# A change to a kernel

A Trainium2 kernel in Tile. Each change is traced through the code before it is run; then its result is given, and at the end why.

## The inputs

From the reference program:

~~~python
D_MODEL = 1024
BATCH = 1
SEQ = 1024
DEPTH = 2
GRID_W = 64
CTX_LEN = 256
HEAD_DIM = 64
A_HEADS = 8
A_KV_HEADS = 2
B_HEADS = 8
NB_KH_MAX = 8
NB_KW = 16
C_HEADS = 16
C_KV_HEADS = 2
C_WINDOW = 128
Q_BLOCK = 128
D_FF = 2816
CONV_W = 3
ROPE_THETA = 10000.0
LN_EPS = 1e-5
RMS_EPS = 1e-6
NEG = -1e30
DN_ALPHA = (2 * DEPTH) ** 0.25
DN_BETA = (8 * DEPTH) ** -0.25
N_EVEN = (DEPTH + 1) // 2
N_ODD = DEPTH // 2
A_Q = A_HEADS * HEAD_DIM
A_KV = A_KV_HEADS * HEAD_DIM
B_W = B_HEADS * HEAD_DIM
EVEN_IN = A_Q + 2 * A_KV + 3 * B_W
EVEN_MIX = A_Q + B_W
C_Q = C_HEADS * HEAD_DIM
C_KV = C_KV_HEADS * HEAD_DIM
ODD_IN = C_Q + 2 * C_KV
ODD_MIX = C_Q
kernel_name = 'hybrid_dit_gqa_natten_swa_convffn'
_drawn_inputs = setup_inputs
def setup_inputs(seed: int = 0) -> dict:
    key = jax.random.key(seed)
    ks = jax.random.split(key, 24)
    nrm = jax.random.normal
    f32 = jnp.float32
    return {
        'x': nrm(ks[0], (BATCH, SEQ, D_MODEL), f32),
        'c': nrm(ks[1], (BATCH, D_MODEL), f32),
        'ctx': nrm(ks[2], (BATCH, CTX_LEN, D_MODEL), f32),
        'c_ctx': nrm(ks[3], (D_MODEL,), f32),
        'ada_w': nrm(ks[4], (DEPTH, D_MODEL, 6 * D_MODEL), f32) * (0.5 * D_MODEL ** -0.5),
        'ada_b': nrm(ks[5], (DEPTH, 6 * D_MODEL), f32) * 0.02,
        'ln_g': 1.0 + 0.02 * nrm(ks[6], (DEPTH, 2, D_MODEL), f32),
        'ln_b': 0.02 * nrm(ks[7], (DEPTH, 2, D_MODEL), f32),
        'ev_w_in': nrm(ks[8], (N_EVEN, D_MODEL, EVEN_IN), f32) * D_MODEL ** -0.5,
        'ev_w_out': nrm(ks[9], (N_EVEN, EVEN_MIX, D_MODEL), f32) * (EVEN_MIX ** -0.5 * DN_BETA),
        'ev_q_gain': 1.0 + 0.02 * nrm(ks[10], (N_EVEN, HEAD_DIM), f32),
        'ev_k_gain': 1.0 + 0.02 * nrm(ks[11], (N_EVEN, HEAD_DIM), f32),
        'ev_rpb': 0.5 * nrm(ks[12], (N_EVEN, B_HEADS, 2 * NB_KH_MAX - 1, 2 * NB_KW - 1), f32),
        'od_w_in': nrm(ks[13], (N_ODD, D_MODEL, ODD_IN), f32) * D_MODEL ** -0.5,
        'od_w_out': nrm(ks[14], (N_ODD, ODD_MIX, D_MODEL), f32) * (ODD_MIX ** -0.5 * DN_BETA),
        'od_sink': nrm(ks[15], (N_ODD, C_HEADS), f32),
        'ffn_w_up': nrm(ks[16], (DEPTH, D_MODEL, 2 * D_FF), f32) * D_MODEL ** -0.5,
        'ffn_conv_w': nrm(ks[17], (DEPTH, CONV_W, 2 * D_FF), f32) * CONV_W ** -0.5,
        'ffn_conv_b': 0.02 * nrm(ks[18], (DEPTH, 2 * D_FF), f32),
        'ffn_w_down': nrm(ks[19], (DEPTH, D_FF, D_MODEL), f32) * (D_FF ** -0.5 * DN_BETA),
    }
def setup_inputs(seed=0):
    import zlib
    import numpy as np
    out = dict(_drawn_inputs(seed))
    spreads = {}
    factors = {'ctx': 5.948,
     'ada_b': 6.028,
     'ev_q_gain': 8.0,
     'ev_k_gain': 8.0,
     'ev_rpb': 42.631,
     'od_sink': 42.365,
     'ffn_conv_b': 8.0}
    for name, (base, spread) in spreads.items():
        noise = np.random.default_rng([zlib.crc32(name.encode()), seed]).standard_normal(out[name].shape)
        drawn = base * np.exp(spread * noise) if base else spread * noise
        out[name] = __import__('jax').numpy.asarray(drawn.astype(out[name].dtype))
    for name, factor in factors.items():
        out[name] = (out[name] * factor).astype(out[name].dtype)
    return out
~~~

## The kernel

This version passes the check below. Parts that the changes do not touch are left out, as marked.

~~~python
import math
from contextlib import ExitStack
import concourse.bass as bass
import concourse.tile as tile
from concourse import mybir
from concourse.masks import make_identity
from concourse._compat import with_exitstack
F = mybir.dt.float32
R = mybir.dt.float32r
AF = mybir.ActivationFunctionType
ALU = mybir.AluOpType
AX = mybir.AxisListType
PSUM = bass.MemoryType.PSUM
D = 1024
KT = 8
NLAT = 8
# ... lines 17 to 28 left out
def f32(ap):
    return ap.bitcast(F)
class Kern:
    def __init__(self, ctx, tc, io, upto=99, dbg=None):
        self.ctx, self.tc, self.nc, self.io = ctx, tc, tc.nc, io
        self.upto, self.dbg = upto, dbg or {}
        self.n = 0
# ... lines 36 to 38 left out
    def pool(self, name, bufs=1, side=None, space=None):
# ... lines 40 to 42 left out
        return self.tc.tile_pool(
            name=self.nm(name), bufs=bufs, side=side, reuse_waits="tile", **kw
        )
    def t(self, pool, shape, tag, dt=F, bufs=None):
        kw = {} if bufs is None else {"bufs": bufs}
        return pool.tile(shape, dt, tag=tag, name=self.nm(tag), **kw)
# ... lines 49 to 59 left out
        self.ident = self.t(cst, [128, 128], "ident")
# ... lines 61 to 74 left out
        for nm, sh in (
            ("qA", [4, 128, 2, TALL]), ("kA", [1, 128, 2, TALL]), ("vA", [TALL, 2, HD]),
            ("qB", [4, 128, 2, TALL]), ("kB", [4, 128, 2, TALL]), ("vB", [TALL, 8, HD]),
            ("yT0", [D, TALL]), ("x1", [TLAT, D]), ("x1c", [TCTX, D]),
            ("xnc", [TCTX, D]), ("x2", [TLAT, D]), ("ada", [2, 2, 6, D]), ("adp", [6, 128, D]),
            ("qC0", [4, 128, 2, TLAT]), ("qC1", [4, 128, 2, TLAT]), ("kC", [1, 128, 2, TALL]), ("vC", [TALL, 2, HD]),
# ... lines 81 to 110 left out
    def cols_late(self, tp, ppool, rows, tag, pool=None, bufs=1):
# ... lines 112 to 125 left out
    def cols(self, tp, ppool, rows, tag, pool=None, bufs=1):
# ... lines 127 to 181 left out
    def ada_items(self, tp, bank, jobs, W=256, nraw=1, nacc=2):
# ... lines 183 to 254 left out
        ps = bank()
# ... lines 256 to 278 left out
        ps = bank()
# ... lines 280 to 286 left out
    def mod_cols(self, tp, pp, lg, lb, mods, tag):
        nc = self.nc
        rows = [self.row128(lg), self.row128(lb)]
# ... lines 290 to 303 left out
    def stats(self, st, s6):
        nc = self.nc
        mv = self.t(st, [128, 2], "mv", bufs=3)
        nc.vector.bn_aggr(mv, s6.rearrange("p a b -> p (a b)"))
        rs = self.t(st, [128, 1], "rs", bufs=3)
        nc.gpsimd.tensor_scalar(rs, mv[:, 1:2], LN_EPS, 1.0, ALU.add, ALU.mult)
        nc.gpsimd.tensor_tensor(rs, rs, self.mhalf[:, :1], ALU.pow)
        return mv, rs
    def ln(self, st, z, s6, both):
        nc = self.nc
        mv, rs = self.stats(st, s6)
        n = 512 if both else D
        if both:
            nm = self.t(st, [128, 1], "nm")
# ... lines 318 to 322 left out
    def build_hT(self, st, pp, xn, ab, hi, lo, bufs=2, tags=("tr", "tr"), eng=None,
                 qs=(0, 1)):
        nc = self.nc
        for q in qs:
            ps = self.t(pp, [128, 512], tags[q]).rearrange("p (j t) -> p j t", j=4)
            for j in range(4):
                k = 4 * q + j
                nc.tensor.transpose(
                    ps[:, j, :], xn[:, k * 128 : (k + 1) * 128], self.ident
                )
            sg = self.t(st, [128, 4, 128], "hst", bufs=bufs)
            for j in range(4):
                k = 4 * q + j
                nc.scalar.activation(
                    sg[:, j, :], ps[:, j, :], AF.Identity,
                    bias=ab[:, 1, k : k + 1], scale=ab[:, 0, k : k + 1],
                )
            h, l, s = hi[:, 4 * q : 4 * q + 4], lo[:, 4 * q : 4 * q + 4], sg
            nc.vector.tensor_copy(h, s)
            (eng or nc.gpsimd).tensor_sub(l, s, f32(h))
    def mm3(self, ps, lh, ll, rh, rl, first, last):
        nc = self.nc
        nc.tensor.matmul(ps, lh, rh, start=first, stop=False)
        nc.tensor.matmul(ps, lh, rl, start=False, stop=False)
        nc.tensor.matmul(ps, ll, rh, start=False, stop=last)
    def prod_tok(self, pp, hT, t, ws, n):
        hi, lo, o = hT(t)
        ps = self.t(pp, [128, 512], "mm")
# ... lines 351 to 388 left out
    def hi_lo(self, st, ps, m, n, tag, scale=None):
# ... lines 390 to 399 left out
    def put_T(self, st, pp, src, nh, dst, t, scale=None):
        nc = self.nc
        m = nh // 2
        ps = self.t(pp, [128, 4, 128], "tr")
# ... lines 404 to 413 left out
    def l0_project(self):
# ... lines 415 to 417 left out
        H = [
# ... lines 419 to 423 left out
        xs = io["x"].rearrange("(r s c) d -> s r c d", r=16, s=8, c=8)
# ... lines 425 to 443 left out
        st = e1.enter_context(self.pool("st"))
# ... lines 445 to 452 left out
        def group(i, k):
# ... lines 454 to 459 left out
            nc.scalar.activation(
                sg[:, :n], ps[:, :n], AF.Identity,
                bias=m0[:, 0, k, v : v + 1], scale=m0[:, 1, k, v : v + 1],
            )
            hi = H[i][0][:, k].rearrange("p (j t) -> p j t", t=128)
            lo = H[i][1][:, k].rearrange("p (j t) -> p j t", t=128)
# ... lines 466 to 476 left out
        for nm, g in (("q", gq), ("k", gk)):
# ... lines 478 to 537 left out
        late = []
# ... lines 539 to 666 left out
    def smax1(self, sp, P, n, negm, nsink=None):
# ... lines 668 to 677 left out
    def pipeline(self, slices):
        fifo, late, pend = [], [], []
# ... lines 680 to 684 left out
        def take(pop, chunk, keep):
            flush(keep)
            n = 0
            while fifo and pop > 0:
# ... lines 689 to 691 left out
                w, first, last, bank = fifo.pop(0)
# ... lines 693 to 726 left out
    def pv4_banks(self, tp, pt, O, P, cols, vv, vts, dst, sp, queue):
        nc = self.nc
        m = len(cols)
        def bank(i):
# ... lines 731 to 739 left out
            def late():
                for a in range(2):
                    nc.tensor.matmul(
                        O[a * HD : (a + 1) * HD], vv[:, vts[i], :],
                        pT[:, a * 256 : (a + 1) * 256], start=(i == 0), stop=(i == m - 1),
                        skip_group_check=True,
                    )
                if i == m - 1:
                    y = self.t(sp, [128, 2, 128], "y", bufs=3)
                    nc.scalar.copy(y.rearrange("p a b -> p (a b)"), O)
                    queue.dma_start(dst, y)
            return late
        return [(1, i == 0, i == m - 1, lambda i=i: bank(i)) for i in range(m)]
    def pv2_banks(self, tp, pt, box, o, po, P, cols, v_of, vts, first, last, done):
        nc = self.nc
        m = len(cols)
        def bank(i):
# ... lines 757 to 767 left out
            def late():
                if i == 0 and first:
                    box["O"] = self.t(po, [128, 512], "pv")
                O = box["O"][:, o : o + 128]
                for x in range(n):
                    for a in range(2):
                        s = 2 * x + a
                        nc.tensor.matmul(
                            O[a * HD : (a + 1) * HD], v_of(a, vts[i + x]),
                            pT[:, s * 128 : (s + 1) * 128],
                            start=(i + x == 0), stop=(i + x == m - 1),
                            skip_group_check=True,
                        )
                if i + 2 >= m and last:
                    done()
# ... lines 783 to 789 left out
    def attn_ab(self):
        with ExitStack() as es:
            Pp = es.enter_context(self.pool("aP", bufs=8, side="right"))
            tp = es.enter_context(self.pool("aT", bufs=9, side="right"))
            sp = es.enter_context(self.pool("asm", bufs=2, side="right"))
# ... lines 795 to 800 left out
            sb, first, bias = self.slices_b(pools, es, eb)
# ... lines 802 to 808 left out
    def groups_a(self, pools):
        nc, d = self.nc, self.d
        Pp, tp, sp, ps, pt, po = pools
        kp, qp = self.ak, self.aq
        if True:
            kvs, qb = {}, {}
            def group(kv, t, first):
# ... lines 816 to 828 left out
                def ctx_part():
                    kk = kvs[kv][0]
                    qs = qb[kv, t - t % 2]
# ... lines 832 to 852 left out
                def lat_part(j):
                    kk = kvs[kv][0]
                    qs = qb[kv, t - t % 2]
# ... lines 856 to 898 left out
    def slices_b(self, pools, es, eb):
        nc, d, io = self.nc, self.d, self.io
        Pp, tp, sp, ps, pt, po = pools
# ... lines 902 to 935 left out
        def bias(j, a):
# ... lines 937 to 946 left out
        def unit(j, gs, box):
            kk, qs = hd[j]["k"], hd[j]["q"]
# ... lines 949 to 969 left out
            lo, hi = max(g - 1, 0), min(g + 2, NLAT)
# ... lines 971 to 988 left out
        def banks(j, gs, box):
# ... lines 990 to 1007 left out
            lo, hi = max(g - 1, 0), min(g + 2, NLAT)
# ... lines 1009 to 1083 left out
    def out_project(self, w_out, yT, order, xsrc, gate_of, finish, st, wx, pp,
# ... lines 1085 to 1100 left out
        for t in order:
# ... lines 1102 to 1120 left out
            s6 = self.t(st, [128, 2, 6], "s6", bufs=3)
# ... lines 1122 to 1146 left out
    def open_h2(self, name, n, side="right", off=0, pad=0):
# ... lines 1148 to 1150 left out
    def l0_out(self, h2l, h2c, pu):
        nc, io, d = self.nc, self.io, self.d
        with ExitStack() as es:
# ... lines 1154 to 1167 left out
            xs = io["x"].rearrange("(r s c) d -> s r c d", r=16, s=8, c=8)
# ... lines 1169 to 1173 left out
            def finish(t, xn):
                if t < NLAT:
                    self.build_B(st, pt, xn, self.m1[0], h2l, t, d["T0"], nc.gpsimd)
                    dst = xd[t]
                else:
                    o = slice((t - 8) * 128, (t - 7) * 128)
                    hi, lo = (v[:, :, o] for v in h2c)
                    self.build_hT(st, pt, xn, self.m1[1], hi, lo, bufs=3)
                    dst = d["x1c"][o, :]
                nc.gpsimd.dma_start(dst, xn)
            def first_up():
                W = self.early = {}
# ... lines 1186 to 1207 left out
    def ctx_up(self, pu, ws, h):
        T = h[0].shape[2]
        ps = self.t(pu, [128, 2, T], "u")
# ... lines 1211 to 1217 left out
    def ffn(self, pu0, h, xsrc, gate_row, norm, W, dT, finish):
        nc, io = self.nc, self.io
        T = h[0].shape[2]
        nt = T // 128
        NP = NF // 2
# ... lines 1223 to 1229 left out
        with ExitStack() as es, self.tc.manual_schedule(engines=every):
# ... lines 1231 to 1235 left out
            pd = es.enter_context(self.pool("fd", space=PSUM))
# ... lines 1237 to 1240 left out
            u, rows, raws, gts, wd, gb, make = W["u"], {}, {}, {}, {}, [], {}
            def row(f):
                rows[f] = self.t(raw, [128, D], "raw")
                nc.sync.dma_start(rows[f], dn[:, f, :])
# ... lines 1245 to 1261 left out
            for f in range(1, NP + 2):
# ... lines 1263 to 1283 left out
                new = []
# ... lines 1285 to 1333 left out
    def build_B(self, st, pp, xn, ab, B, t, dT, queue):
# ... lines 1335 to 1338 left out
        for q in range(2):
# ... lines 1340 to 1346 left out
            for j in range(4):
                k = 4 * q + j
                nc.scalar.activation(
                    s[:, j, :], ps[:, j, :], AF.Identity,
                    bias=ab[:, 1, k : k + 1], scale=ab[:, 0, k : k + 1],
# ... lines 1352 to 1368 left out
    def build_B1(self, st, pp, xn, ab, B, t, dT):
# ... lines 1370 to 1373 left out
        for q in range(2):
# ... lines 1375 to 1381 left out
            for j in range(4):
                k = 4 * q + j
                nc.scalar.activation(
                    s[:, j, :], ps[:, j, :], AF.Identity,
                    bias=ab[:, 1, k : k + 1], scale=ab[:, 0, k : k + 1],
# ... lines 1387 to 1430 left out
    def first_parts(self, l):
        def f():
            W = self.all_parts(self.up_raws(l, 0))
            self.early = (W, self.up_raws(l, 1))
# ... lines 1435 to 1443 left out
    def up_parts(self, raws):
# ... lines 1445 to 1448 left out
        def half(i, v):
# ... lines 1450 to 1481 left out
    def load_T(self, tp, stage, dT, m, off):
        nc = self.nc
        h, lo = (self.at(tp, (4, 512), f"T{m}{x}", o, o) for x, o in (("h", off), ("l", 0)))
        rs = [stage(c) for c in range(2)]
        n, J = dT.shape[2], dT.shape[4]
        part = [(0, 0, n // 2), (1, n // 2, n - 1), (1, n - 1, n)]
        def rows(c, a, b):
            if J == 128 and b == n:
                return self.tlast[m].unsqueeze(1)
            r = rs[c].rearrange("p a k j -> p (a k j)").rearrange(
                "p (t k j) -> p t k j", k=4, j=J
            )
            return r[:, a - c * n // 2 : b - c * n // 2]
# ... lines 1495 to 1503 left out
    def ffn2(self, l, B, hps, T, dT, xsrc, gate_row, view, begin, finish, norm, jobs=(),
# ... lines 1505 to 1507 left out
        NP = NF // 2
        E = mybir.EngineType
        every = {E.PE, E.Activation, E.DVE, E.Pool, E.SP}
        with ExitStack() as es:
# ... lines 1512 to 1546 left out
            def centre(u, f):
                cv = self.t(up, [128, TLAT], "cv", bufs=2)
                nc.scalar.activation(
                    cv, u, AF.Identity, bias=cc[3][:, f : f + 1], scale=cc[1][:, f : f + 1]
                )
                return cv
            def sides(cv, u, f):
                n = TLAT - 1
                for o, i, x in ((1, 0, 0), (0, 1, 2)):
                    nc.vector.scalar_tensor_tensor(
                        cv[:, o : o + n], u[:, i : i + n], cc[x][:, f : f + 1],
                        cv[:, o : o + n], ALU.mult, ALU.add,
                    )
            class conv:
                def __init__(s, ua, ug, p):
                    s.u, s.p = (ua, ug), p
# ... lines 1563 to 1575 left out
            class none:
# ... lines 1577 to 1579 left out
            if pre:
                W = early[0][0]
# ... lines 1582 to 1692 left out
        with ExitStack() as es, self.tc.manual_schedule(engines=every):
            zp = es.enter_context(self.pool("fz"))
            gp[0] = es.enter_context(self.pool("fgs", bufs=2 * last + 2 - len(share[1])))
            pd = es.enter_context(self.pool("fd", space=PSUM))
            z = [self.t(zp, [128, D], f"z{t}") for t in range(NLAT)]
            s6 = [self.t(zp, [128, 2, 6], f"s6{t}") for t in range(NLAT)]
            gate = self.t(zp, [128, D], "gate")
            def mm(i, t, ps):
                w, x = ga[i][t // 4], wd[i]
                c = slice((t % 4) * 128, (t % 4) * 128 + 128)
                self.mm3(ps, w[:, 0, c], w[:, 1, c], x[:, 0], x[:, 1],
                         i % NP == 0, i % NP == NP - 1)
            def add(n, t, tt):
                s = slice(n * 512, (n + 1) * 512)
                nc.vector.tensor_add(z[t][:, s], z[t][:, s], tt)
                nc.vector.bn_stats(s6[t][:, n], z[t][:, s])
            es2 = ExitStack()
            rp[:] = [es2.enter_context(self.pool("fr", bufs=6, side="right"))]
            with ExitStack() as e2:
                tp = e2.enter_context(self.pool("ft", side="right"))
                gb = [self.t(tp, [128, D], f"gb{x}") for x in range(2)]
                def rows(t):
                    nc.sync.dma_start(z[t], xsrc(t))
                def scale(t):
                    nc.vector.tensor_mul(z[t], z[t], gb[0])
                    nc.vector.tensor_add(z[t], z[t], gb[1])
                bank = [self.t(pd, [128, 512], f"d{t}") for t in range(NLAT)]
                side = self.ada_ahead(tp, jobs[10:], nc.gpsimd)
                tts = []
                for i in range(NP):
                    for j in range(4 if i == 0 else i + last, i + last + 1):
                        load(j)
                    if i == 1:
                        for x, row in zip(gb, norm):
                            self.bcast(x, row)
                        self.bcast(gate, gate_row)
                    if 2 <= i < 2 + NLAT:
                        rows(i - 2)
                    for t in range(NLAT):
                        mm(i, t, bank[t])
                        if i == NP - 1:
                            tts.append(self.t(tp, [128, 512], "tt", bufs=NLAT))
                            nc.vector.tensor_mul(tts[t], bank[t], gate[:, :512])
                    if i == 2:
                        for x in gb:
                            nc.vector.tensor_scalar(x, x, ALPHA, None, ALU.mult)
                    if 4 <= i < 4 + NLAT:
                        scale(i - 4)
                    if i:
                        next(side, None)
                bank = [self.t(pd, [128, 512], f"d{t}") for t in range(NLAT)]
                for i in range(NP, NP + 4):
                    load(i + last)
                    for t in range(NLAT):
                        mm(i, t, bank[t])
                    next(side, None)
                    for t in (2 * (i - NP), 2 * (i - NP) + 1):
                        add(0, t, tts[t])
                for _ in side:
                    pass
            for i in range(NP + 4, 2 * NP - last):
                load(i + last)
                for t in range(NLAT):
                    mm(i, t, bank[t])
# ... lines 1757 to 1782 stand in the diff
        HF = NF // 4
        def load(tag, i, n):
            r = self.t(tp, [128, 512], tag)
            nc.sync.dma_start(r, w[:, f + i * HF, n * 512 : (n + 1) * 512])
            return r
        def sub(o, x, y, i):
            nc.vector.tensor_sub(o, x, y)
            nc.gpsimd.dma_start(V[i * HF + f], o)
        for f in range(HF):
# ... lines 1792 to 1806 left out
    def ffn7(self, l, B, hps, T, dT, xsrc, gate_row, view, begin, finish, norm,
# ... lines 1808 to 1810 left out
        NP = NF // 2
# ... lines 1812 to 1814 left out
        with ExitStack() as es:
# ... lines 1816 to 1836 left out
            def raw():
                rp.append(rp.pop(0))
                return self.t(rp[0], [128, 2, 512], "raw")
            def load(j):
# ... lines 1841 to 1850 left out
                for i, w in enumerate(self.split([r[:, i] for i in range(m)], 512)):
                    wd[s + i] = w
                if j < 3:
                    for i, w in enumerate(self.split([g[:, i] for i in range(m)], 512)):
# ... lines 1855 to 1864 left out
            def centre(tag, u, f):
                cv = self.t(up, [128, TLAT], tag)
                nc.scalar.activation(
                    cv, u, AF.Identity, bias=cc[3][:, f : f + 1], scale=cc[1][:, f : f + 1]
                )
                return cv
            def sides(cv, u, f):
                n = TLAT - 1
                for o, i, x in ((1, 0, 0), (0, 1, 2)):
                    nc.vector.scalar_tensor_tensor(
                        cv[:, o : o + n], u[:, i : i + n], cc[x][:, f : f + 1],
                        cv[:, o : o + n], ALU.mult, ALU.add,
# ... lines 1877 to 1879 left out
            half = {}
            class conv:
                def __init__(s, ua, ug, i):
                    s.u, s.i, s.p = (ua, ug), i, ORDER[i]
# ... lines 1884 to 1893 left out
                def store(s):
                    f, x = s.i // 2, s.a
                    nc.vector.tensor_mul(x, x, s.g)
                    if s.i % 2 == 0:
                        half["k"] = x
# ... lines 1899 to 1902 left out
                    k = half["k"]
                    nc.vector.tensor_add(k[:, 512:], k[:, 512:], x[:, 512:])
                    put(0, f, k[:, 512:])
                def mix(s):
                    f, x, k = s.i // 2, s.a, half["k"]
# ... lines 1908 to 1915 left out
            class none:
# ... lines 1917 to 1919 left out
            if pre:
                W = early[0][0]
# ... lines 1922 to 2033 left out
        with ExitStack() as es, self.tc.manual_schedule(engines=every):
            zp = es.enter_context(self.pool("fz"))
            gp[0] = es.enter_context(self.pool("fgs", bufs=6))
            pd = es.enter_context(self.pool("fd", space=PSUM))
            z = [self.t(zp, [128, D], f"z{t}") for t in range(NLAT)]
            s6 = [self.t(zp, [128, 2, 6], f"s6{t}") for t in range(NLAT)]
# ... lines 2040 to 2044 left out
            gb = [self.t(gbp, [128, D], f"gb{x}") for x in range(2)]
            rp[:] = [fr]
            X, Y = ([self.t(pd, [128, 512], f"d{x}{t}") for t in range(4)] for x in "xy")
            banks = (Y, X, X, Y, Y, X, Y)
            NS = 7 * HF
            last = 9
            def mm(i, t):
                q, f = divmod(i, HF)
                c = slice(t * 128, t * 128 + 128)
                for k, (a, b) in enumerate(((0, 0), (0, 1), (1, 0))):
                    nc.tensor.matmul(
                        banks[q][t], ga[i][:, a, c], wd[i][:, b],
                        start=q < 2 and f + k == 0, stop=f == HF - 1 and k == 2,
                        skip_group_check=True,
                    )
            def evict(t, n, ps, v=None):
# ... lines 2061 to 2068 left out
                nc.vector.bn_stats(s6[t][:, n], z[t][:, s])
            def scale(t):
                nc.vector.tensor_mul(z[t], z[t], gb[0])
                nc.vector.tensor_add(z[t], z[t], gb[1])
            def end(t):
                finish(t, z[t], s6[t])[0]()
            jobs = {}
            def job(i, f, *a):
                jobs.setdefault(i, []).append(lambda: f(*a))
            def start():
                for x, row in zip(gb, norm):
                    self.bcast(x, row)
                self.bcast(gate, gate_row)
            def alpha():
                for x in gb:
                    nc.vector.tensor_scalar(x, x, ALPHA, None, ALU.mult)
# ... lines 2085 to 2088 left out
            for t in range(NLAT):
                job(8 + 3 * t, lambda t: nc.sync.dma_start(z[t], xsrc(t)), t)
                job((20 + 3 * t) if t < 4 else (46 + 2 * (t - 4)), scale, t)
            job(16, alpha)
            job(36, begin, es, pd)
# ... lines 2094 to 2103 left out
            for i in range(NS - last):
# ... lines 2105 to 2109 left out
                for t in range(4):
                    mm(i, t)
                for f in jobs.pop(i, ()):
                    f()
            assert not jobs and 2 * ahead > NS
            for t in range(4):
                for i in range(NS - last, NS):
                    mm(i, t)
                evict(4 + t, 0, Y[t])
                end(4 + t)
    def scale_rows(self, x, dr, g, b):
        nc = self.nc
        nc.vector.tensor_mul(x, x, g)
        nc.vector.tensor_add(x, x, b)
        nc.gpsimd.dma_start(dr, x)
    def l1_project(self, H, abc, wkv, kv):
        nc, io, d = self.nc, self.io, self.d
        with ExitStack() as es:
# ... lines 2128 to 2136 left out
            nc.vector.tensor_scalar(snk, snk, -1.0, None, ALU.mult)
# ... lines 2138 to 2141 left out
            def hT(t):
                if t < NLAT:
                    return H["l"][0], H["l"][1], t * 128
                return H["c"][0], H["c"][1], (t - 8) * 128
            gb, xs = {}, {}
            def load_rows(t):
                if t == 0:
                    for n in ("ln_g", "ln_b"):
                        gb[n] = self.t(st, [128, 512], n)
                        self.bcast(gb[n], io[n][0, 1, :512])
                if t < NLAT:
                    x = self.t(self.raw, [128, D], "raw")[:, :512]
                    xs[t] = x, d["x2"][t * 128 : (t + 1) * 128, :512]
                    nc.sync.dma_start(*xs[t])
            def ev_kv(t, ps):
                self.put_v(st, ps[:, 128:256], 2, d["vC"][t * 128 : (t + 1) * 128])
                k = self.t(st, [128, 512], "q", bufs=3)
                r = H["r"] if t < 2 else rp
                if t < NLAT:
                    self.rope(st, ps, 2, r[:, t, 0:HD], r[:, t, HD:], k[:, :128])
                else:
                    nc.scalar.copy(k[:, :128], ps[:, :128])
                return lambda: self.put_T(st, pt, k, 2, d["kC"], t)
            def ev_q(h0):
                def ev(t, ps):
# ... lines 2167 to 2171 left out
                    if h0:
                        load_rows(t + 1)
                        self.scale_rows(*xs.pop(t), gb["ln_g"], gb["ln_b"])
# ... lines 2175 to 2186 left out
                yield
                for _ in self.ada_sum(
                    st, lambda: self.t(pa, [128, 512], "small"), acc, 1, 0, part, o, 512
                ):
                    yield
            def products(t, ws, n, evac):
                hi, lo, o = hT(t)
                ps = self.t(pp, [128, 512], "mm")
                for k in range(KT):
                    self.mm3(
# ... lines 2197 to 2205 stand in the diff
                s6 = self.t(st, [128, 2, 6], "s6c")
                for i in range(2):
                    nc.vector.bn_stats(s6[:, i, :], xc[:, i * 512 : (i + 1) * 512])
                mv, rs = self.stats(st, s6)
                nm = self.t(st, [128, 1], "nmc")
                nc.vector.tensor_scalar(nm, mv[:, 0:1], rs, -1.0, ALU.mult, ALU.mult)
                nc.scalar.activation(xc, xc, AF.Identity, bias=nm, scale=rs)
                return xc
            def turn_c(t, xc):
                hi, lo = (v[:, :, t * 128 : (t + 1) * 128] for v in H["c"])
                self.build_hT(st, pt, xc, abc, hi, lo, bufs=2, eng=nc.vector)
            late, xc, sums = [], {}, {}
            warm = self.t(st, [128, 1], "warm")
            def sum_load(t):
                if t < NLAT:
                    sums[t] = sum_rows(t)
# ... lines 2222 to 2233 stand in the diff
                    sum_load(t + 1)
                    if t in (2, 3):
                        xc[t - 2] = rows_c(t - 2)
                    products(t, wq, 512, ev_q(0))
                    if t in (3, 4):
                        turn_c(t - 3, xc[t - 3])
                    next(sums[t])
                    for _ in sums.pop(t - 1, ()):
                        pass
                    if t == 5:
                        for c in (8, 9):
# ... lines 2245 to 2250 stand in the diff
                    products(t, wq2, 512, ev_q(512))
                    if t == 0:
                        for _ in sums.pop(NLAT - 1):
                            pass
                    if t == 3:
                        self.cqb = {(0, 0, 0): self.load_qC(self.cq, 0, 0, 0)}
                        a = d["ada"]
                        self.m3 = self.mod_cols(
                            st, pa, io["ln_g"][1, 0], io["ln_b"][1, 0],
# ... lines 2260 to 2263 left out
                self.q_last = late.pop()
                for f in late:
                    f()
    def load_kvC(self, kp, kv):
        d = self.d
        return (
            self.load_k(kp, d["kC"][0, kv * HD : (kv + 1) * HD]),
            self.load_v(kp, d["vC"][:, kv]),
        )
    def load_qC(self, qp, kv, t, b):
        return self.load_q(
            qp, self.d[f"qC{kv}"][2 * b : 2 * b + 2, :, :, t * 128 : t * 128 + 256]
        )
    def attn_c(self):
        nc, d, io = self.nc, self.d, self.io
        self.mix = (4, 10)
        with self.eC as es:
# ... lines 2281 to 2284 left out
            sp = es.enter_context(self.pool("csm", bufs=2, side="right"))
# ... lines 2286 to 2288 left out
            def row():
                return self.t(Pp, [128, 641], "P")[:, :512]
            def turn_last():
                ps = self.t(pt, [128, 512], "T").rearrange("p (j t) -> p j t", j=4)
                for j in range(4):
                    nc.tensor.transpose(
                        ps[:, j], self.q_last[:, j * 128 : (j + 1) * 128], self.ident
                    )
                dv = d["qC1"].rearrange("j p l t -> l p j t")
                for l, v in enumerate(self.hi_lo(self.ring, ps, 4, 128, "w", HD ** -0.5)):
                    nc.sync.dma_start(dv[l][:, :, TLAT - 128 :], v)
            xs, gb = {}, []
            def x_load(t):
                if t == 0:
# ... lines 2303 to 2310 stand in the diff
                    io["w_out1"], i // 2, i % 2, row()
# ... lines 2312 to 2321 stand in the diff
            def group(kv, t, b):
                lo, hi = max(t - 1, 0), min(t + 2, NLAT)
                o = 640 if t == 0 else 0
                n = 256 + (hi - lo) * 128
                h0 = kv * 8 + b * 4
                ts = slice(t * 128, (t + 1) * 128)
                box = {}
                def load():
                    if t == 0 and b == 0 and kv not in kvs:
                        kvs[kv] = self.load_kvC(kp, kv)
                    if t % 2 == 0 and (kv, t, b) not in qb:
                        qb[kv, t, b] = self.load_qC(qp, kv, t, b)
                def scores():
# ... lines 2335 to 2337 left out
                    def unit(j):
                        def f():
                            if j == 0:
                                negm[0] = self.t(sp, [128, 4], "nm", bufs=3)
                            kk, vv = kvs[kv]
                            qs = qb[kv, t - t % 2, b]
                            s = [self.t(ps, [128, 1024], "S") for _ in range(2)]
                            for c, k in (
                                (slice(256, 512), slice(TLAT, TALL)),
                                (slice(512, 256 + n), slice(lo * 128, hi * 128)),
                            ):
                                self.qk_pair(
                                    [x[:, c] for x in s], qs[:, j], kk, qt, k
                                )
                            for a in range(2):
                                h = 2 * j + a
                                p = self.t(Pp, [128, 641], "P")
                                nc.vector.tensor_tensor_reduce(
                                    p[:, :n], s[a][:, 256 : 256 + n], msk[:, o : o + n], -1.0,
                                    snk[:, h0 + h : h0 + h + 1], ALU.add, ALU.min,
                                    negm[0][:, h : h + 1],
                                )
                                P.append(p)
                                self.smax1(
                                    sp, p, n, negm[0][:, h : h + 1], snk[:, h0 + h : h0 + h + 1]
                                )
# ... lines 2364 to 2367 left out
                def values():
                    return self.pv4_banks(
                        tp, pt, O[:, t % 2 * 256 : t % 2 * 256 + 256], box["P"], [128 * i for i in range(n // 128)], kvs[kv][1],
                        [8, 9] + list(range(lo, hi)),
                        d["yT1"][h0 * 64 : h0 * 64 + 256, ts].rearrange(
                            "(a p) t -> p a t", p=128
                        ), sp, nc.scalar if t >= 6 else nc.sync,
                    )
                return load, scores
            with self.manual_pe():
                self.pipeline(self.slices([
                    group(kv, t + i, b) for t in range(0, NLAT, 2)
                    for kv in range(2) for b in range(2) for i in range(2)
                ], side))
    def l1_out(self, h2l, px):
        nc, io, d = self.nc, self.io, self.d
        with ExitStack() as es:
# ... lines 2385 to 2393 left out
            def rows(name):
                return lambda t: d[name][t * 128 : (t + 1) * 128, :]
            def finish(t, xn):
                self.build_B1(st, pt, xn, ab, h2l, t, d["T1"])
                nc.gpsimd.dma_start(rows("x3")(t), xn)
# ... lines 2399 to 2416 left out
            self.out_project(
                io["w_out1"], d["yT1"], list(range(8)),
                rows("x2"), lambda t: gate, finish, st, wx, pp,
                after=first_x, last=rest, mid=weights,
            )
    def run(self):
# ... lines 2423 to 2429 left out
        def rows(name):
            return lambda t: d[name][t * 128 : (t + 1) * 128, :]
# ... lines 2432 to 2439 left out
        box, H, HP = {}, {}, []
        def finish_c(st, z):
            for t in range(2):
                nc.gpsimd.dma_start(rows("xnc")(t), z[t])
        norm = (io["ln_g"][0, 0], io["ln_b"][0, 0])
        hT, T = self.ffn(pu0, h2c, rows("x1c"), a[0, 1, 5], norm, self.early, d["T0"], finish_c)
        hps = [hl, hT]
        hc.__exit__(None, None, None)
        pu.__exit__(None, None, None)
        def begin_l(es, pd):
            p, H["l"] = self.open_h2("h1l", TLAT)
            HP.append(p)
            HP.append(self.pool("rp0", side="right"))
            H["r"] = self.t(HP[-1].__enter__(), [128, 2, 128], "rp")
# ... lines 2454 to 2473 stand in the diff
            if i == 0:
                for k in (0, 4):
                    wraw.append(self.t(self.raw, [128, 4, 256], "raw"))
                    nc.sync.dma_start(wraw[-1], wv[:, k : k + 4, 1024:1280])
            for r in (wraw[0][:, :2], wraw[0][:, 2:]) if i == 0 else (wraw[1][:, 2 * i - 2 : 2 * i],):
                (w2,) = self.split([r], 512)
                v = w2.rearrange("p l (k n) -> p l k n", n=256)
                wkv.extend((v[:, 0, k], v[:, 1, k]) for k in range(2))
# ... lines 2482 to 2488 stand in the diff
                         *wkv[k], k == 0, k == KT - 1)
            nc.scalar.copy(kv[t], ps[:, :256])
        def view0(u, h):
            return u.rearrange("p (h r s c) -> p h s r c", h=2, r=8, s=8)[:, h]
        def view1(u, h):
            return u[:, h * 512 : (h + 1) * 512]
        self.ffn2(0, h2l, hps, T, d["T0"], rows("x1"), a[0, 0, 5], view0, begin_l, finish_l, norm,
                  jobs=[(1, p, 0, o) for p in (2, 3, 4, 5) for o in range(0, D, 256)], early=self.early, ahead=ahead, fill=fill)
        p, H["c"] = self.open_h2("h1c", TCTX)
        HP.append(p)
# ... lines 2499 to 2502 left out
        self.l1_project(H, self.m2[1], wkv, kv)
# ... lines 2504 to 2515 left out
        def begin_o(es, pd):
# ... lines 2517 to 2521 left out
        def finish_o(t, z, s6):
            st = box["st"]
            mv, rs = self.stats(st, s6)
            def norm_t():
                nc.vector.scalar_tensor_tensor(
                    z, z, mv[:, 0:1], box["g"], ALU.subtract, ALU.mult
                )
                nc.vector.scalar_tensor_tensor(z, z, rs, box["b"], ALU.mult, ALU.add)
                q = nc.gpsimd if t < 4 else nc.sync
                q.dma_start(io["out"][t * 128 : (t + 1) * 128, :], z)
            return norm_t, None
        self.ffn7(1, h2l, [hl, pxc], {}, d["T1"], rows("x3"), a[1, 0, 5], view1, begin_o, finish_o,
# ... lines 2534 to 2559 left out
def _constants():
# ... lines 2561 to 2575 left out
    rs = np.clip(r - 4, 0, 8)
    row = (r[None, :] >= rs[:, None]) & (r[None, :] < rs[:, None] + 8)
    mb = [row] * 3
    for s in range(3):
        dx = (8 * (s - 1) + c)[None, :] - c[:, None]
        mb.append((dx >= -8) & (dx <= 7))
# ... lines 2582 to 2604 left out
def kernel(**inputs):
# ... lines 2606 to 2620 left out
    io["out"] = nc.dram_tensor("out_0_dram", (1024, 1024), F, kind="ExternalOutput").ap()
# ... lines 2622 to 2625 left out
~~~

## The check

Each version is built for the chip and then run in the instruction-level simulator with its race detector on. The run must end, and the outputs must be finite and agree with the reference within bounds. A version can fail by a data race, a semaphore race, a deadlock, NaN or inf, wrong values, a read of memory that it has not written, or a refusal by the build. The simulator fills memory that was never written with NaN and refuses most reads of bytes that still belong to an earlier tile. Tile gives a tile its slot at its first write; tiles of one tag take their slots in the order in which the code first writes them, while other ready work may be reordered; a deadlock over slots is found when the kernel is built. The race detector takes semaphore waits and drains, with what follows from them, as order. Queue order serves between TensorE's matmuls and transposes, except in the row-tile case below; on another engine it does not order a compute instruction's write after an earlier compute instruction's read, whatever the distance. It also counts as data races, when nothing orders them, two engines on one PSUM bank and 32-partition quadrant, reads included; two matmuls from different row tiles of one tiling mode into one bank and quadrant; and two Pool instructions in which different Q7 cores both read or both write the same 16 partitions, the cores being counted from each operand's start partition. A wait on an engine's compute instruction covers its earlier compute instructions. Most reads of SBUF or PSUM bytes last written under another tensor's name are refused, padding included.

## Change 1, to the kernel above

~~~diff
--- before.py
+++ after.py
@@ -1757,26 +1757,40 @@
             es2.close()
             begin(es, pd)
             tp2 = es.enter_context(self.pool("ft2", bufs=2))
-            late = []
             ahead(0)
+            F = [None] * NLAT
+            half = 2 * NP - last + last // 2
             for t in range(NLAT):
                 if t in (4, 6):
                     ahead(t // 2 - 1)
-                for i in range(2 * NP - last, 2 * NP):
+                for i in range(2 * NP - last, half):
+                    mm(i, t, bank[t])
+                if t > 1:
+                    F[t - 2].turn(t - 2)
+                if t > 0:
+                    F[t - 1].scale()
+                if t > 1:
+                    F[t - 2].cast(0)
+                for i in range(half, 2 * NP):
                     mm(i, t, bank[t])
                 tt = self.t(tp2, [128, 512], "tt")
                 nc.vector.tensor_mul(tt, bank[t], gate[:, 512:])
                 add(1, t, tt)
-                norm_t, new = finish(t, z[t], s6[t])
-                old = late.pop(0) if len(late) > 1 else lambda q: None
-                old(0)
-                norm_t()
-                old(1)
-                late.append(new)
-            for i, f in enumerate(late):
-                fill(i, self.t(pd, [128, 512], f"d{i}"))
-                f(0)
-                f(1)
+                F[t] = finish(t, z[t], s6[t])
+                if t > 1:
+                    F[t - 2].cast(1)
+            def d(i):
+                return self.t(pd, [128, 512], f"d{i}")
+            fill(0, d(0))
+            F[6].turn(2)
+            F[7].scale()
+            F[6].cast(0)
+            F[6].cast(1)
+            fill(1, d(1))
+            fill(2, d(4))
+            F[7].turn(5)
+            F[7].cast(0)
+            F[7].cast(1)
     def mix_down(self, tp, l):
         nc, V = self.nc, self.d["V"]
         w = self.io["down"][l].rearrange("(f p) n -> p f n", p=128)
@@ -2197,9 +2211,9 @@
                         ps[:, :n], hi[:, k, o : o + 128], lo[:, k, o : o + 128],
                         ws[k][0][:, :n], ws[k][1][:, :n], k == 0, k == KT - 1,
                     )
-                late.append(evac(t, ps))
                 if len(late) > 2:
                     late.pop(0)()
+                late.append(evac(t, ps))
             def rows_c(t):
                 xc = self.t(self.raw, [128, D], "raw")
                 nc.sync.dma_start(xc, d["xnc"][t * 128 : (t + 1) * 128, :])
@@ -2222,12 +2236,11 @@
                     next(sums[t])
             E = mybir.EngineType
             with self.tc.manual_schedule(engines={E.PE, E.DVE}):
-                for t in range(NLAT):
-                    if t < 2:
-                        late.append(ev_kv(t, kv[t]))
-                    else:
-                        products(t, wkv, 256, ev_kv)
-                    if t == 1:
+                for t in range(3):
+                    late.append(ev_kv(t, kv[t]))
+                for t in range(3, NLAT):
+                    products(t, wkv, 256, ev_kv)
+                    if t == 3:
                         wq = self.load_in(w, 0, 512, nc.vector)
                 sum_load(0)
                 for t in range(NLAT):
@@ -2245,6 +2258,7 @@
                             products(c, wkv, 256, ev_kv)
                         wq2 = self.load_in(w, 512, 512, nc.vector, range(4))
                 wq2 += self.load_in(w, 512, 512, nc.vector, range(4, KT))
+                late.pop(0)()
                 self.ckv = {0: self.load_kvC(self.ck, 0)}
                 load_rows(0)
                 for t in range(NLAT):
@@ -2303,8 +2317,9 @@
                     for n in ("ln_g", "ln_b"):
                         gb.append(self.t(sp, [128, 512], n, bufs=1))
                         self.bcast(gb[-1], io[n][0, 1, 512:])
-                xs[t] = self.t(sp, [128, 512], "xs"), d["x2"][t * 128 : (t + 1) * 128, 512:]
+                xs[t] = row(), d["x2"][t * 128 : (t + 1) * 128, 512:]
                 nc.sync.dma_start(*xs[t])
+                self.scale_rows(*xs[t], *gb)
             side = {1: turn_last, 4: lambda: self.out_rows(io["w_out1"], 2)}
             for i in range(4):
                 side[12 + 3 * i] = lambda i=i: self.out_weight(
@@ -2312,10 +2327,9 @@
                 )
             def out_first():
                 self.out_y(d["yT1"], 0, [row(), row()])
-            for t in range(NLAT):
-                side[5 + 3 * t] = lambda t=t: x_load(t)
-                side[7 + 3 * t] = lambda t=t: self.scale_rows(*xs.pop(t), *gb)
-            side[27] = out_first
+            for t, g in enumerate((6, 8, 10, 14, 17, 20, 23, 25)):
+                side[g] = lambda t=t: x_load(t)
+            side[28] = out_first
             msk, snk = self.msnk
             kvs, qb = self.ckv, self.cqb
             O = self.t(po, [128, 512], "pv")
@@ -2454,20 +2468,41 @@
             nc.sync.dma_start(H["r"], io["rope1"][:, :2])
             box["st"] = es.enter_context(self.pool("finl"))
             box["pd"] = pd
-        def finish_l(t, z, s6):
-            mv, rs = self.stats(box["st"], s6)
-            def norm_t():
-                nm = self.t(box["st"], [128, 1], "nmr", bufs=3)
-                nc.vector.tensor_scalar(nm, mv[:, 0:1], rs, -1.0, ALU.mult, ALU.mult)
-                nc.scalar.activation(z, z, AF.Identity, bias=nm, scale=rs)
-            def late(q):
-                hi, lo = (v[:, :, t * 128 : (t + 1) * 128] for v in H["l"])
-                b = min(t, NLAT - 2) + q
-                self.build_hT(box["st"], box["pd"], z, self.m2[0], hi, lo,
-                              tags=(f"d{b}",) * 2, eng=nc.vector, qs=(q,))
+        kern = self
+        class finish_l:
+            def __init__(s, t, z, s6):
+                s.t, s.z = t, z
+                s.mv, s.rs = kern.stats(box["st"], s6)
+            def scale(s):
+                nm = kern.t(box["st"], [128, 1], "nmr", bufs=3)
+                nc.vector.tensor_scalar(nm, s.mv[:, 0:1], s.rs, -1.0, ALU.mult, ALU.mult)
+                nc.scalar.activation(s.z, s.z, AF.Identity, bias=nm, scale=s.rs)
+            def turn(s, b):
+                s.h = []
+                for q in range(2):
+                    ps = kern.t(box["pd"], [128, 512], f"d{b + q}")
+                    ps = ps.rearrange("p (k t) -> p k t", k=4)
+                    s.h.append(kern.t(box["st"], [128, 4, 128], "hst", bufs=2))
+                    for j in range(4):
+                        k = 4 * q + j
+                        nc.tensor.transpose(
+                            ps[:, j], s.z[:, k * 128 : (k + 1) * 128], kern.ident
+                        )
+                    for j in range(4):
+                        k = 4 * q + j
+                        nc.scalar.activation(
+                            s.h[q][:, j], ps[:, j], AF.Identity,
+                            bias=kern.m2[0][:, 1, k : k + 1],
+                            scale=kern.m2[0][:, 0, k : k + 1],
+                        )
+            def cast(s, q):
+                hi, lo = (
+                    v[:, 4 * q : 4 * q + 4, s.t * 128 : (s.t + 1) * 128] for v in H["l"]
+                )
+                nc.vector.tensor_copy(hi, s.h[q])
+                nc.vector.tensor_sub(lo, s.h[q], f32(hi))
                 if q == 1:
-                    nc.sync.dma_start(rows("x2")(t), z)
-            return norm_t, late
+                    nc.sync.dma_start(rows("x2")(s.t), s.z)
         wraw, wkv, kv = [], [], []
         def ahead(i):
             wv = io["w_in1"].rearrange("(k p) n -> p k n", p=128)
@@ -2482,7 +2517,7 @@
         def fill(t, ps):
             if t == 0:
                 sb = self.t(self.ring, [128, 2, 512], "w")
-                kv.extend(sb[:, i, :256] for i in range(2))
+                kv.extend(sb[:, i, o : o + 256] for o in (0, 256) for i in range(2))
             (hi, lo), o = H["l"], t * 128
             for k in range(KT):
                 self.mm3(ps[:, :256], hi[:, k, o : o + 128], lo[:, k, o : o + 128],
~~~

### Trace

1. The hunks in order.
   - `ffn2` tail: the last matmul run is cut at `half`. `turn`, `scale` and `cast` of earlier tiles go between and after the halves, with `turn` on PSUM tags `d0`..`d6`. Three `fill` calls go to `d0`, `d1`, `d4`. New local names are `F` and `half`; `d` is given to a helper.
   - `products`: the pop of `late` moves ahead of `evac`.
   - K/V loop: tiles 0 to 2 come from `kv`, products run from 3, and `wq` loads after t=3.
   - One extra `late.pop(0)()` before `load_kvC`.
   - `attn_c`: the x rows move from tag `xs` to a `P` row, scaling follows at once, and the side indices move.
   - `finish_l` becomes a class; `hst` has bufs=2.
   - `fill`: `kv` has four 256-wide views of one `[128, 2, 512]` ring tile.

2. Which PSUM banks does `turn` take while sums are open? `F[t - 2].turn(t - 2)` allocates `d{t-2}` and `d{t-1}`.
   - At t=2: d0 and d1. `bank[0]` and `bank[1]` were last read by `tensor_mul(tt, bank[t], ...)` in trips 0 and 1, already issued.
   - At t=4: d2 and d3; d2 was also used by `turn(1)` at t=3, whose ACT reads are already issued.
   - At t=7: d5 and d6; `bank[6]` was read in trip 6, and `bank[7]` is d7, untouched.
   - In no trip is `d{t}` taken. The sum of `bank[t]`, split at `half`, therefore keeps its bits: by the Trainium skill's PSUM page a `first_mm` clears its own 2 KiB bank only, and each `d` tile is one bank.

3. Does the split lose or repeat a product? `range(2 * NP - last, half)` and `range(half, 2 * NP)` join with no gap for any `last`, which is set in a left-out line. `i % NP == NP - 1` still falls at i=21, the end of the second run. The sums are unchanged.

4. Is each z scaled before it is turned? `F[t - 1].scale()` runs in trip t and `F[t - 2].turn` in trip t, so F[0] is scaled at t=1 and turned at t=2. F[5] is scaled at t=6, turned and cast at t=7. F[6] is scaled at t=7 and turned after the loop; F[7] is scaled after that and turned with d5 and d6. All eight tiles get `scale`, `turn`, `cast(0)` and `cast(1)`, and each `cast(1)` sends its z to `x2`.

5. Every engine here is in written order, so can `hst` with two slots lock? A turn writes h[0] and h[1]; `cast(0)` precedes the second half and `cast(1)` ends the trip. The next turn's ACT writes need exactly those two DVE reads, both written earlier. After the loop, F[5]'s `cast(1)` precedes F[6]'s turn, and F[6]'s casts precede F[7]'s. `mv` and `rs` have three slots; when trip t writes F[t]'s, only F[t-1]'s could still be near use, and its `scale` stands earlier in the same trip. No wait points forward.

6. Are the final banks free and the fill inputs present? d0 was last read by F[0]'s turn, d1 by F[1]'s, d4 by F[4]'s. d2 and d3 for F[6] were last read by turns 2 and 3; d5 and d6 for F[7] by F[5]'s turn. `fill` 0, 1, 2 read `H["l"]` columns of tiles 0, 1, 2, cast in trips 2 to 4. `wkv` is complete: `ahead(0)`, then `ahead(1)` at t=4 and `ahead(2)` at t=6 give two splits, one and one, eight entries.

7. `kv` views: the order `for o in (0, 256) for i in range(2)` gives kv[0]=sb[:,0,:256], kv[1]=sb[:,1,:256], kv[2]=sb[:,0,256:], kv[3]=sb[:,1,256:]. The first three are disjoint and written by the three fills; kv[3] is never written, and `for t in range(3)` never reads it.

8. Operands of the class: transposes are fp32 of 128 columns into a quarter bank, ACT reads PSUM into SBUF, and DVE does the copy and subtract in SBUF with shapes [128,4,128]. All are legal. The closures `nc`, `rows`, `box`, `kern` resolve from `run`.

9. Do the new names break `ffn2`? `F` becomes local there, hiding the dtype. `t` takes `dt=F` as a default bound when the method was defined, and `f32` reads the module's `F`, so neither is affected. The shown `ffn2` lines use neither `F` nor `half` earlier. Some of its lines are left out; no shown line goes wrong.

10. The `q` tiles have bufs=3; can the new order ask for a fourth? After three `ev_kv`, `late` has k0, k1, k2, all slots full. `products(3)` issues its matmuls, pops k0, whose `put_T` reads it, and only then calls `evac`, which writes the fourth k into k0's slot. From there three are live at most, with the release always issued before the claim. Had the append stayed first, the fourth would have waited on a later transpose; the moved line closes that.

11. Is `kC` whole before `load_kvC` reads it? At t=5 the list ends as [q5, k8, k9]. At t=6 q5 is popped, leaving [k8, k9, q6]; at t=7 k8 is popped, leaving [k9, q6, q7]. The added `late.pop(0)()` runs k9, so the last `kC` write stands before the read. At the second loop's t=0 the length is 2, so nothing is popped; before t=7 there are three entries, one pops, and the end is [r5, r6, last]. `self.q_last = late.pop()` still takes the last item, and the other two run.

12. Ring: `sb` is last read by `ev_kv(2, ...)`, before `load_in` at t==3 asks for more `w` slots. On the printed lines the longer hold does not pass a later claim.

13. `attn_c` rows: the row is filled by DMA, scaled by DVE in place, and stored by `scale_rows`. `gb` is filled at t==0 before use. Side keys 6, 8, 10, 14, 17, 20, 23, 25 miss 1, 4, 12, 15, 18, 21, 28, and 32 groups exist. Can the extra `P` row lock the pool? Its bufs are in a left-out line. The row's release needs only its own DMA and DVE work, no PE instruction; its claim is one slot at a group, as `out_weight` makes with `row()`, while `out_first` claims two. Each x2 half-row is read, scaled and written once, with the write behind the tile's DVE result.

14. No failure follows from the printed lines. The riskiest access is the transposes of `F[t - 2].turn` into `d{t-1}` beside the open `bank[t]`; the `tensor_mul` of trip t-1 closes it, being the last reader of `bank[t-1]` and issued first. What remains is the unseen `P` slot count and the hidden `ffn2` lines. The forecast is that the run ends with right values.

Verdict before the run: it passes the check (chance of passing: 83 in 100).

### Result

The version passed the check.

## Why change 1 passed

A near version produced NaN or inf:

~~~text
NonfiniteError: kC_25_93 has 16384 nan elements, 10%
~~~

From that version to this one:

~~~diff
--- before.py
+++ after.py
@@ -2259,4 +2259,5 @@
                         wq2 = self.load_in(w, 512, 512, nc.vector, range(4))
                 wq2 += self.load_in(w, 512, 512, nc.vector, range(4, KT))
+                late.pop(0)()
                 self.ckv = {0: self.load_kvC(self.ck, 0)}
                 load_rows(0)
~~~

The weak point is the deferred write of `kC`. With `late.append(evac(t, ps))` now after the pop, `late` holds three entries after each product instead of two.

The queue after the products of tiles 8 and 9 is [q5, k8, k9]. The trips t=6 and t=7 pop q5 and k8, leaving [k9, q6, q7]. The closure of tile 9, `self.put_T(st, pt, k, 2, d["kC"], t)`, has then not been issued when `load_kvC(self.ck, 0)` loads `kC`. The added `late.pop(0)()` issues it first. In the kernel before the change, the pop after the append left only [q6, q7], so k9 had already run.

The near version differs only by that line. Its message fits: `kC[0, kv * HD : (kv + 1) * HD]` covers 64 × 2 × 1280 = 163840 elements, and one 128-token tile is 64 × 2 × 128 = 16384, which is 10%. The message names no tile; tile 9 follows from the queue. The rule is the check's: memory never written holds NaN.

On a chip. No chip run of this version is shown, and a pass in the simulator leaves that open.

The trace in hindsight. The forecast was right. Step 11 decided it: it replayed `late` through t=5, 6 and 7, found k9 still queued, and tied the added pop to the last `kC` write before the read. The near version confirms that.

One detail of step 3 is false: the second run does not end at i=21. The line that sets `NF` is left out, but `D_FF` = 2816 makes 22 row tiles of 128, and `if 4 <= i < 4 + NLAT` inside `for i in range(NP)` needs an `NP` of at least 12, so `NP` is 22. The second run ends at i=43; i=21 closes the sum of the first 512 columns. The step's conclusion stands, since `i % NP == NP - 1` also holds at `2 * NP - 1`. 

Step 12, on the ring's slots, and the `P` slot count in step 13 rested on left-out lines, as did step 9 in part; the pass settles those doubts for the simulator. Step 10's remark on the append staying first was not run. Step 14 named the transposes into `d{t-1}` as the riskiest access, whereas the line tested by the near version was the pop in step 11.

To carry over. When a change to a deferred-work queue lets it hold one more entry, replay the queue up to each read of what its closures write, and check that the last writing closure has been popped by then.
